# A change to a kernel

A Trainium2 kernel in raw Bass. Each change is traced through the code before it is run; then its result is given, and at the end why.

## The inputs

From the reference program:

~~~python
D_MODEL = 2048
BATCH = 1
SEQ = 256
DEPTH = 2
GRID_W = 64
CTX_LEN = 256
N_EVEN = (DEPTH + 1) // 2
N_ODD = DEPTH // 2
POOL_WINDOWS = (2, 4, 8, 16)
N_POOL = 4
POOL_W = D_MODEL // 2
POOL_GROUP = POOL_W // N_POOL
RWKV_W = D_MODEL // 2
RWKV_HEAD = 64
RWKV_HEADS = RWKV_W // RWKV_HEAD
LORA_W = 64
GN_EPS = 64e-5
ATT_HEADS = 16
HEAD_DIM = D_MODEL // ATT_HEADS
KV_HEADS = 4
GROUP = ATT_HEADS // KV_HEADS
ATT_W = ATT_HEADS * HEAD_DIM
KV_W = KV_HEADS * HEAD_DIM
AXIS_DIM = HEAD_DIM // 2
ROPE_THETA = 10000.0
Q_BLOCK = 128
EV_GATE_W = POOL_W + RWKV_W
EV_IN = POOL_W + 3 * RWKV_W + 4 * LORA_W + EV_GATE_W
EV_SPLITS = (POOL_W, POOL_W + RWKV_W, POOL_W + 2 * RWKV_W, POOL_W + 3 * RWKV_W,
             POOL_W + 3 * RWKV_W + 2 * LORA_W, POOL_W + 3 * RWKV_W + 4 * LORA_W)
OD_IN = ATT_W + 2 * KV_W + ATT_W
DEEPNORM_ALPHA = (2 * DEPTH) ** 0.25
DEEPNORM_BETA = (8 * DEPTH) ** -0.25
DEPTH_2 = 1
N_MEM = 256
D_MIX = D_MODEL
GROUP_W = D_MIX // 4
GLA_HEADS = 4
def setup_inputs(seed=0):
    out = dict(first_inputs(seed))
    for name, value in second_inputs(seed + 1).items():
        if name != "x":
            out[name + "_2"] = value
    return out
def setup_inputs(seed=0):
    import zlib
    import numpy as np
    out = dict(_drawn_inputs(seed))
    spreads = {}
    factors = {'c_ctx': 2.729,
     'mod_b': 8.0,
     'pool_scale': 8.0,
     'rw_mu_lora': 4.712,
     'rw_w2': 8.0,
     'rw_a0': 8.0,
     'rw_k_k': 8.0,
     'rw_k_a': 7.379,
     'rw_gn_g': 8.0,
     'rw_gn_b': 8.0,
     'q_norm_g': 8.0,
     'k_norm_g': 8.0,
     'gla_gk_b_2': 5.535,
     'gla_norm_g_2': 8.0,
     'hy_ffn_b1_2': 8.0,
     'hy_ffn_b2_2': 7.44,
     'hy_sin_freq_2': 8.0,
     'grp_norm_g_2': 4.238,
     'mem_norm_g_2': 8.0,
     'final_norm_g_2': 2.741}
    for name, (base, spread) in spreads.items():
        noise = np.random.default_rng([zlib.crc32(name.encode()), seed]).standard_normal(out[name].shape)
        drawn = base * np.exp(spread * noise) if base else spread * noise
        out[name] = __import__('jax').numpy.asarray(drawn.astype(out[name].dtype))
    for name, factor in factors.items():
        out[name] = (out[name] * factor).astype(out[name].dtype)
    return out
~~~

## The kernel

This version passes the check below. Parts that the changes do not touch are left out, as marked.

~~~python
from contextlib import ExitStack
import numpy as np
import concourse.bass as bass
from concourse import mybir
F32 = mybir.dt.float32
F32R = mybir.dt.float32r
ALU = mybir.AluOpType
ACT = mybir.ActivationFunctionType
AXX = mybir.AxisListType.X
P = 128
D = 2048
KT = D // P
T = 256
SEQ2 = 2 * T
HPS = 8
# ... lines 16 to 23 stand in the diff
ALPHA = 4.0 ** 0.25
C1 = -0.5 * float(np.exp(-0.5))
# ... lines 26 to 30 left out
EV_R, EV_K, EV_V, EV_WD, EV_AD, EV_G = 1024, 2048, 3072, 4096, 4224, 4352
# ... lines 32 to 34 left out
def _pack(parts):
    at, cols, off = {}, [], 0
    for name, a in parts:
        a = np.asarray(a, np.float64)
        full = np.zeros((P, a.shape[1]))
        full[: a.shape[0]] = a
        at[name] = (off, a.shape[1])
# ... lines 42 to 70 left out
        lo, hi = np.clip(t - w // 2, 0, T), np.clip(t - w // 2 + w, 0, T)
# ... lines 72 to 106 left out
    tt = pos / np.float32(T)
# ... lines 108 to 120 left out
VECS = [
# ... lines 122 to 130 left out
for _n, _, _w in VECS:
# ... lines 132 to 138 left out
    cols = [np.asarray(x[key], np.float32).reshape(-1, P).T for _, key, _ in VECS]
# ... lines 140 to 148 left out
MUL, ADD, SUB, POW = ALU.mult, ALU.add, ALU.subtract, ALU.pow
LAT, CTX = 0, 1
SHIFT, SCALE, GATE = 0, 1, 2
ENGINES = ("dve", "act", "pool", "pe")
class Turn:
    def __init__(self, items):
        self.items, self.n = items, 0
    def next(self):
        self.n += 1
        return self.items[(self.n - 1) % len(self.items)]
class Space:
    def __init__(self, ap, base, end):
        self.ap, self.at, self.end = ap, base, end
    def take(self, n):
        a, self.at = self.at, self.at + n
        assert self.at <= self.end, (self.at, self.end)
        return self.ap[:, a:a + n]
class Table:
    def __init__(self):
        self.named, self.counts, self.sems = {}, {}, {}
    def again(self, sems):
        self.counts, self.sems = {}, sems
    def at(self, *name):
        return self.named.get(name) or self.unknown(name)
# ... lines 173 to 176 left out
    def then_inc(self, sem, n):
        return self
class Eng:
    def __init__(self, e, table, sem):
        self.e, self.table, self.sem, self.had, self.tail = e, table, sem, {}, None
    def on(self, sem):
        self.sem = sem
    def n(self, *names, sem=None, by=1):
        s = sem or self.sem
        c = self.table.counts[s] = self.table.counts.get(s, 0) + by
        for name in names:
            self.table.named[name] = (s, c)
        if sem is None:
            self.tail = (s, c)
        return self.table.sems.get(s), by
    def here(self, *name):
        self.table.named[name] = self.tail
    def last(self):
        return self.tail
    def wait_ge(self, sem, count):
        if self.e is not None and self.had.get(sem, 0) < count:
            self.had[sem] = count
            self.e.wait_ge(self.table.sems[sem], count)
    def tt(self, o, a, b, op):
        return Nothing() if self.e is None else self.e.tensor_tensor(o, a, b, op)
    def ts(self, o, a, s1, s2, op0, op1=None):
        if self.e is None:
            return Nothing()
        return self.e.tensor_scalar(o, a, s1, None, op0) if op1 is None else self.e.tensor_scalar(o, a, s1, s2, op0, op1)
    def stt(self, o, a, s, b, op0, op1):
        return Nothing() if self.e is None else self.e.scalar_tensor_tensor(o, a, s, b, op0, op1)
# ... lines 208 to 223 left out
    def act(self, o, a, f, scale=1.0, bias=0.0, accum=None):
        if self.e is None:
            return Nothing()
        if accum is not None:
            return self.e.activation(o, a, f, bias=bias, scale=scale, accum_out=accum)
        return self.e.activation(o, a, f, bias=bias, scale=scale)
    def mm(self, o, l, r, start, stop):
        return Nothing() if self.e is None else self.e.matmul(o, l, r, start=start, stop=stop)
    def tr(self, o, a, ident):
        return Nothing() if self.e is None else self.e.transpose(o, a, ident)
    def dma(self, o, a):
        return Nothing() if self.e is None else self.e.dma_start(o, a)
class Piece:
    def __init__(self, slot, use, base, m, n, after):
        self.slot, self.use, self.base, self.m, self.n, self.after = slot, use, base, m, n, after
        self.name = (slot, use)
class Group:
    def __init__(self, act_, kt, tiles, w, c0, n, kind, args, done, is_feats, rot):
# ... lines 242 to 247 stand in the diff
        self.piece = None
        self.part, self.part_use = number % 3, number // 3
# ... lines 250 to 255 left out
def w_src(w, k0, nk, c0, n):
    return w.rearrange("(k p) n -> p k n", p=P)[:, k0:k0 + nk, c0:c0 + n]
# ... lines 258 to 261 left out
class Lane:
    def __init__(self, take):
        t = take
        self.r, self.v, self.kp, self.t1 = (t(256) for _ in range(4))
        self.AR = t(512).rearrange("p (c a t) -> p c a t", c=2, a=2)
        self.B, self.K = t(256), t(256)
        fd = t(512)
        self.BDf, self.KDf = fd[:, 0:256], fd[:, 256:512]
        self.Vt = t(256).rearrange("p (c h n) -> p c h n", c=2, h=2)
        self.S = [t(64), t(64)]
        self.dc = t(16)
        o = t(3584)
        q = lambda a: o[:, a:a + 256]
        self.rs, self.sq, self.k, self.lw, self.bc, self.ag, self.kk, self.bb = (q(256 * i) for i in range(8))
        self.BE = o[:, 2048:2560]
        self.E = o[:, 2560:3328]
        self.E3 = [self.E[:, 256 * i:256 * i + 256] for i in range(3)]
        self.E2D = q(3328)
        hc = lambda ap: ap.rearrange("p (h c a n) -> p h c a n", h=2, c=2, a=2)
        self.LR, self.KR = hc(o[:, 0:512]), hc(o[:, 512:1024])
        self.X = o[:, 1024:1536].rearrange("p (c h n) -> p c h n", c=2, h=2)
        self.Xf = o[:, 1024:1536]
        self.BKD = o[:, 1536:2048]
        self.BD = o[:, 1536:1792].rearrange("p (c h n) -> p c h n", c=2, h=2)
        self.KD = o[:, 1792:2048].rearrange("p (c h n) -> p c h n", c=2, h=2)
        self.Z = [o[:, a:a + 768].rearrange("p (c h x n) -> p c h x n", c=2, h=2, x=3) for a in (2048, 2816)]
        self.G, self.DI, self.Q = q(2048), q(2304), q(2560)
        self.y, self.yc, self.ysq = q(2816), q(3072), q(3328)
class Pair:
    def __init__(self, name, x, hi, k, R):
        self.name = name
        self.x = x.rearrange("p (k t) -> p k t", k=k)
        t = self.x.shape[2]
        four = lambda ap: [R(ap[:, i * t:(i + 4) * t]).rearrange("p (k t) -> p k t", k=4) for i in range(0, k, 4)]
        lo4, hi4 = four(x), four(hi)
        self.lo = [lo4[i // 4][:, i % 4, :] for i in range(k)]
        self.hi = [hi4[i // 4][:, i % 4, :] for i in range(k)]
    def cols(self, k, tl=None):
        c = slice(0, self.x.shape[2]) if tl is None else slice(tl * P, tl * P + P)
        return self.hi[k][:, c], self.lo[k][:, c]
class Mixed(Pair):
    def __init__(self, name, lo, hi, R):
        self.name, self.x = name, lo
        self.lo, self.hi = [R(a) for a in lo], [R(a) for a in hi]
    def cols(self, k, tl=None):
        c = slice(tl * P, tl * P + P)
        return self.hi[k][:, c], self.lo[k][:, c]
def layout(nc, ctx, I, out):
    M = Memory()
    M.I, M.out = I, out
    def sb(name, n):
        return ctx.enter_context(nc.sbuf_tensor(name, [P, n], F32))
# ... lines 314 to 317 left out
    M.bank = [ctx.enter_context(nc.psum_tensor(f"bank{i}", [P, 512], F32))[:] for i in range(2)]
    lanes = [ctx.enter_context(nc.psum_tensor(f"lane{i}", [P, 1536], F32))[:] for i in range(2)]
    M.bank += [a[:, 512 * i:512 * i + 512] for a in lanes for i in range(3)]
    M.pair = [a[:, 0:1024].rearrange("p (b n) -> p b n", b=2) for a in lanes]
    M.cm = sb("cm", cm_np.shape[1])[:]
    M.vec = sb("vec", NVEC)[:]
    M.vx = sb("vx", 16)[:]
    M.smod = sb("smod", KT * 32)[:]
    M.smv = M.smod.rearrange("p (k s) -> p k s", s=32)
    M.mrows = sb("mrows", 512)[:]
    M.modv = sb("modv", 192)[:]
    M.small = sb("small", 64)[:]
    M.st2 = sb("st2", 64)[:]
    M.ring = sb("ring", RING * PIECE)[:]
# ... lines 332 to 336 left out
    def R(ap):
# ... lines 338 to 341 left out
    at = lambda o, n: arena[:, o:o + n]
    XR = free_words - 3 * PIECE
# ... lines 344 to 346 left out
    M.R, M.at = R, at
# ... lines 348 to 350 left out
    M.C = C
    M.ident, M.nh = C("ident"), C("neghalf")
    M.SI = [M.cm[:, cm_at[f"sc{d}"][0]:cm_at[f"sc{d}"][0] + 128] for d in range(2)]
    M.vcol = lambda name, i: M.vec[:, VEC_AT[name][0] + i:VEC_AT[name][0] + i + 1]
    M.v0 = lambda n, w: M.vec[:, VEC_AT[n][0]:VEC_AT[n][0] + w]
    M.w0h, M.a0h, M.omka, M.ps_h = M.small[:, 0:16], M.small[:, 16:32], M.small[:, 32:40], M.small[:, 48:56]
    M.mv = [M.modv[:, 96 * l:96 * l + 96].rearrange("p (f s) -> p f s", s=2) for l in range(2)]
    M.mb = [M.vec[:, VEC_AT["mod_b"][0] + 48 * l:VEC_AT["mod_b"][0] + 48 * l + 48] for l in range(2)]
    def modcol(l, part, ft, side):
        i = 96 * l + (part * 16 + ft) * 2 + side
# ... lines 361 to 369 stand in the diff
    seg2 = lambda ap: ap.rearrange("p (s t) -> p s t", s=2)
    M.wd_p, M.ad_p = seg2(lraw[:, 0:516]), seg2(lraw[:, 516:1032])
    M.rkv = [[seg2(sp.take(516)) for _ in range(3)] for _ in range(2)]
    M.sg = [sp.take(512) for _ in range(2)]
    M.o_d = [lraw[:, 0:512], lraw[:, 512:1024]]
# ... lines 375 to 380 stand in the diff
    M.x_tm = sp.take(4 * D).rearrange("p (t n) -> p t n", t=4)
    mark_pool = sp.at
    M.cpool = sp.take(cp_np.shape[1])
    M.cnt = [M.cpool[:, cp_at[f"cnt{g}"][0]:cp_at[f"cnt{g}"][0] + T].unsqueeze(1).to_broadcast([P, 2, T]) for g in range(4)]
    M.poolw = sp.take(2048).rearrange("p (g k n) -> p g k n", g=4, k=2)
    M.mix = Mixed("mix", [at(mark_mix + k * SEQ2, SEQ2) if k < 8 else at(KT * SEQ2 + (k - 8) * SEQ2, SEQ2) for k in range(KT)],
                  [at(k * SEQ2, SEQ2) for k in range(KT)], R)
    PADW = 272
    M.pads = [sp.take(2 * PADW) for _ in range(8)]
    M.apad = [seg2(a) for a in M.pads]
    M.sums = [[seg2(sp.take(2 * PADW)) for _ in range(2)] for _ in range(2)]
    M.sgp = at(0, 8 * 512).rearrange("p (f t) -> p f t", f=8)
    assert sp.at + 2048 <= XR
    M.pooled = [[seg2(sp.take(512)) for _ in range(2)] for _ in range(2)]
    sp = Space(arena, mark_pool, XR)
    M.gbc = [sp.take(D) for _ in range(2)]
    M.lng, M.lnb = sp.take(D), sp.take(D)
    M.dtmp = sp.take(512)
    lnst = sp.take(128)
    M.lnq = [lnst[:, 32 * tl:32 * tl + 32] for tl in range(4)]
    M.h1l = Pair("h1l", at(0, 4096), at(4096, 4096), KT, R)
    M.h1c = Pair("h1c", at(8192, 4096), at(12288, 4096), KT, R)
    M.xk = M.x_tm[:, 2:4, :]
    sp = Space(arena, XK + 2 * D, XR)
    M.ksb = sp.take(4 * 512).rearrange("p (t n) -> p t n", t=4)
    M.vsb = sp.take(4 * 512).rearrange("p (t n) -> p t n", t=4)
    M.kT = sp.take(4 * 512).rearrange("p (h t) -> p h t", h=4)
    qsb_ = sp.take(2 * D)
    M.qsb = qsb_.rearrange("p (t n) -> p t n", t=2)
    M.rtmp = [sp.take(512) for _ in range(3)]
    M.crope = sp.take(cr_np.shape[1])
    M.rope = lambda nm, tl, x: M.crope[:, cr_at[nm][0] + tl * 64 + 32 * x:cr_at[nm][0] + tl * 64 + 32 * x + 32] \
        .unsqueeze(1).to_broadcast([P, 4, 32])
    M.qg, M.kg = sp.take(P), sp.take(P)
    M.st1 = sp.take(64)
    M.gtmp = [sp.take(T) for _ in range(2)]
    M.gF = Pair("gF", at(8192, 4096), qsb_, KT, R)
    M.qT = at(12288, 4096).rearrange("p (h t) -> p h t", h=16)
    M.pS = [at(16384 + 512 * i, 512) for i in range(4)]
    M.pT = [at(16384 + 2048 + 1024 * i, 1024).rearrange("p (k q) -> p k q", k=4) for i in range(2)]
    M.gb1 = at(XK + 2 * D, D)
    M.lng1, M.lnb1 = at(XK + 3 * D, D), at(XK + 4 * D, D)
    M.hF = Pair("hF", at(0, 4096), at(4096, 4096), KT, R)
    rtm_ = at(RT, 4096)
    M.rtm = rtm_.rearrange("p (t n) -> p t n", t=2)
    sp = Space(arena, M3, XR)
# ... lines 427 to 430 left out
    M.X_ = X_
    M.xcol = lambda name, tl: cx[:, cx_at[name][0] + tl:cx_at[name][0] + tl + 1]
    mark3 = sp.at
    M.mF = Pair("mF", at(MF, 4096), at(GAP, 4096), KT, R)
    gp = Space(arena, GAP, GAP + 4096)
    M.qk = gp.take(4 * T).rearrange("p (f t) -> p f t", f=4)
    M.vg = gp.take(2 * 1024).rearrange("p (t n) -> p t n", t=2)
    M.oacc = gp.take(2 * 512).rearrange("p (t n) -> p t n", t=2)
    M.lr = [sp.take(T) for _ in range(2)]
    M.gkw = [sp.take(T) for _ in range(2)]
    M.lrr = sp.take(64).rearrange("p (t n) -> p t n", t=2)
    M.glg = sp.take(P)
    M.gk, M.gab, M.gbc_ = sp.take(T), sp.take(T), sp.take(T)
    M.gx = sp.take(4 * T)
    M.gx4 = [M.gx[:, T * i:T * i + T] for i in range(4)]
    M.sts = M.gx.rearrange("p (c n) -> p c n", c=8)
    M.qe, M.kd = sp.take(T), sp.take(T)
    M.scm = sp.take(512).rearrange("p (x t) -> p x t", x=4)
    M.gdc = sp.take(8)
    M.uf = sp.take(4 * T).rearrange("p (g t) -> p g t", g=4)
    M.zq_, M.kz_, M.kdz_ = sp.take(2 * T), sp.take(2 * T), sp.take(512)
    M.zq = M.zq_.rearrange("p (h t) -> p h t", h=2)
    M.kz = M.kz_.rearrange("p (h t) -> p h t", h=2)
# ... lines 454 to 516 left out
def order_of_work():
    order = []
    def step(*s):
        order.append(s)
    fillings = [0] * NBANK
    def bank(turn):
        b = turn.next()
        fillings[b] += 1
# ... lines 525 to 541 stand in the diff
    def drain(gen):
        for _ in gen:
            pass
    def weave(main, fill, n=1):
        done = 0.0
        for w in main:
            done += n * (1 if w is None else w)
# ... lines 549 to 590 stand in the diff
        pair = lambda: [bank(p) for p in pair_turns[d]]
        step("shift", d, n, bank(t))
        yield WT[0]
        step("decay", d, n)
        yield WT[1]
# ... lines 596 to 618 left out
        by, bs = bank(t), pair()
# ... lines 620 to 629 left out
        yield WT[10]
        b = bank(t)
        step("gn_sum", d, n, b)
        yield WT[2]
        step("gn_root", d, n, b)
        yield WT[2]
# ... lines 636 to 686 stand in the diff
        return Group(act_, kt, [0, 1, 2, 3], w, c0, 512, kind, args, done, True, 0)
    chores = []
    def finish_chores():
        while chores:
            drain(chores.pop(0))
    def stream(groups, turn):
# ... lines 693 to 702 left out
        def prepare(u):
            g = u.group
            if u.half == 0:
                k0, m2 = u.whole
# ... lines 707 to 709 left out
        def products(u):
            g = u.group
            if u.k == 0:
                g.banks = [bank(turn) for _ in g.tiles]
            step("times_w", u)
            if u.k + u.m == g.kt:
                for b, f in zip(g.banks, g.tiles):
                    step(g.kind, b, f, *g.args)
                if g.done:
                    g.done()
# ... lines 720 to 980 left out
def sync_program(sp, M, order):
    I = M.I
    def fence(name):
        for e in ENGINES:
            sp.wait_ge(*sp.table.at("fence", name, e))
    def load(name, o, a):
        sp.dma(o, a).then_inc(*sp.n((name,), sem=f"ld_{name}", by=16))
    def start():
        load("cm", M.cm, I["k_main"])
        load("vec", M.vec, I["k_vec"])
    def load_piece(pc, w, l, k0, c0):
        if pc.after:
            sp.wait_ge(*sp.table.at(*pc.after))
        src = I[w][l] if l is not None else I[w]
# ... lines 995 to 1002 stand in the diff
                sp.wait_ge(*sp.table.at("rkv_free", hp - 2, e))
        for j, nm in enumerate(("rw_w2", "rw_a2")):
            sp.dma(M.lora[hp % 2][:, j, :], I[nm][:, hp * P:hp * P + P]) \
                .then_inc(*sp.n(("lora", hp), sem=f"ld_lora{hp % 2}", by=16))
    def load_pool():
        fence("first")
        sp.wait_ge(*sp.table.at("pads0"))
        for f in range(8):
            sp.wait_ge(*sp.table.at("spilled", 2 * f))
# ... lines 1012 to 1017 left out
    def pool_done():
# ... lines 1019 to 1021 left out
    def load_ln0():
# ... lines 1023 to 1025 left out
    def rope_load():
# ... lines 1027 to 1053 left out
    def load_fg():
        sp.wait_ge(*sp.table.at("gate_up_read"))
        load("fg", M.fg, row(I["final_norm_g_2"]))
    def finish(tl):
        for h in range(2):
            sp.wait_ge(*sp.table.at("result", tl, h))
            c = slice(1024 * h, 1024 * h + 1024)
# ... lines 1061 to 1067 stand in the diff
            take[s[0]](*s[1:])
def tensor_program(pe, M, order):
    at, C, ident = pe.table.at, M.C, M.ident
    def fresh(b):
        if b[1]:
            pe.wait_ge(*at("free", b[0], b[1] - 1))
# ... lines 1074 to 1077 left out
    def ring(pc):
        return M.ring[:, pc.base:pc.base + pc.m * pc.n].rearrange("p (k n) -> p k n", k=pc.m)
# ... lines 1080 to 1088 left out
    def mod(l, g, pc, k0, b):
# ... lines 1090 to 1098 left out
        i.then_inc(*pe.n(("emptied", *pc.name), ("full", *b)))
    def mod_col(l, g, b):
        fresh(b)
        pe.wait_ge(*at("cm"))
        pe.wait_ge(*at("mod_row", l, g))
# ... lines 1104 to 1120 stand in the diff
            for e in ("dve", "act", "pool"):
                pe.wait_ge(*at("unit_end", d, n - 1, e))
        fresh(b)
        r, cols = slice(64 * d, 64 * d + 64), slice(seg * T, seg * T + T)
# ... lines 1125 to 1129 left out
        pe.mm(bk[:, 256:512], M.lora[hp % 2][r, 1, :], M.ta[r, cols], True, True).then_inc(*pe.n(("full", *b)))
# ... lines 1131 to 1136 left out
    def kk_sum(d, n, b):
# ... lines 1138 to 1143 left out
    def keys(d, n, b):
# ... lines 1145 to 1148 left out
    def turn_AV(d, n, b):
        s = M.lane[d]
        turn4(b, [s.AR[:, 0, 0, :], s.AR[:, 1, 0, :], s.v[:, 0:P], s.v[:, P:2 * P]], ("v", d, n), ("A", d, n))
    def P_LR(d, n, bp):
# ... lines 1153 to 1270 left out
    def state(d, n, i, by, bs):
        s, seg = M.lane[d], n % 2
# ... lines 1273 to 1288 left out
    def centre(d, n, by, b):
# ... lines 1290 to 1298 left out
    def read_out(d, n, b):
        pe.wait_ge(*at("gn_rs", d, n))
        spread(M.lane[d], b)
        pe.here("unit_end", d, n, "pe")
# ... lines 1303 to 1309 stand in the diff
        pe.on("pe_rest")
    def times_w(u):
        g = u.group
        hi, lo = (a[:, 0:u.m * g.n].rearrange("p (k n) -> p k n", k=u.m) for a in M.parts[u.part])
# ... lines 1314 to 1316 left out
        pe.wait_ge(*at("w", u.number))
        end = u.k + u.m == g.kt
# ... lines 1319 to 1542 left out
    def ff_go():
        pe.here("ff", "pe")
# ... lines 1545 to 1551 stand in the diff
        to_mix, fn_channels, fn_tokens, sc_sum, sc_out, x3_done, hy_one, hy_two, hy_taps, hy_filter, hy_rows, hy_there,
        hy_back, kv_done, x_scores, x_turned, x_values, ff_go, load_fg, fence)}
# ... lines 1554 to 1556 left out
def vector_program(v, M, order):
# ... lines 1558 to 1566 left out
    def own():
        v.wait_ge(*v.last())
    def start():
        v.on("dve_even")
        v.zero(M.smod).then_inc(*v.n())
        for i, cv in enumerate(("c", "c_ctx")):
            v.wait_ge(*at("mod_tanh", i))
            v.ts(M.vx, M.vx, 0.5, 0.5, MUL, ADD).then_inc(*v.n())
# ... lines 1575 to 1577 left out
        v.ts(M.w0h, M.v0("w0", 16), 0.5, None, MUL).then_inc(*v.n())
        v.ts(M.a0h, M.v0("a0", 16), 0.5, None, MUL).then_inc(*v.n())
# ... lines 1580 to 1599 stand in the diff
            v.wait_ge(*at("lora_in", j))
            dv = dst.rearrange("p (s t) -> p s t", s=2)
            for d in range(2):
# ... lines 1603 to 1606 left out
                v.tt(dv[r], nb, u, SUB).then_inc(*v.n())
                own()
                v.stt(dv[r], dv[r], M.vec[r, m0:m0 + 1], u, MUL, ADD).then_inc(*v.n(("shifted", j), ("ta",)))
    def gate_in(hp, b):
# ... lines 1611 to 1613 left out
    def shift(d, n, b):
        hp, seg = divmod(n, 2)
# ... lines 1616 to 1624 left out
    def decay(d, n):
# ... lines 1626 to 1723 left out
    def state(d, n, i, by, bs):
        s, seg = M.lane[d], n % 2
# ... lines 1726 to 1738 left out
    def centre(d, n, by, b):
# ... lines 1740 to 1748 left out
    def read_out(d, n, b):
# ... lines 1750 to 1753 left out
        v.ts(s.yc, s.yc, M.vcol("gn_g", d * 8 + hp), M.vcol("gn_b", d * 8 + hp), MUL, ADD).then_inc(*v.n())
        own()
        v.tt(M.o_d[d][:, seg * T:seg * T + T], s.yc, s.t1, ADD).then_inc(*v.n(("o", d, n)))
        v.here("unit_end", d, n, "dve")
    def combine(hp):
        for d in range(2):
# ... lines 1760 to 1766 stand in the diff
        fence("first")
# ... lines 1768 to 1770 left out
        v.ts(M.ps_h, M.v0("pool_scale", 8), 0.5, None, MUL).then_inc(*v.n(("ps_h",)))
    def split_w(u):
        hi, lo = (a[:, 0:u.m * u.group.n].rearrange("p (k n) -> p k n", k=u.m) for a in M.parts[u.part])
        pc = u.piece
# ... lines 1775 to 1777 left out
    def split(name, k):
        p = M.pairs[name]
        v.wait_ge(*at("hi", name, k))
        v.tt(p.lo[k], p.x[:, k, :] if name != "mix" else p.x[k], p.hi[k], SUB).then_inc(*v.n((name, k)))
# ... lines 1782 to 2259 left out
    def finish(tl):
# ... lines 2261 to 2268 left out
        for h in range(2):
# ... lines 2270 to 2276 stand in the diff
        gl_scores, gl_states, gl_out, gl_norm, us_in, uf_in, local_ready, fn_channels, fn_tokens, sc_conv, sc_root, sc_out,
# ... lines 2278 to 2282 left out
def scalar_program(a, M, order):
# ... lines 2284 to 2290 left out
    def own():
        a.wait_ge(*a.last())
    def copied(b, dst, *names, scale=1.0):
        full(b)
        a.act(dst, M.bank[b[0]][:, 0:dst.shape[-1]], ACT.Copy, scale=scale).then_inc(*a.n(("free", *b), *names))
    def start():
        a.on("act_even")
        a.wait_ge(*at("vec"))
        for i, cv in enumerate(("c", "c_ctx")):
            if i:
                a.wait_ge(*at("mod_s", 0))
# ... lines 2302 to 2316 stand in the diff
        full(b)
        a.wait_ge(*at("zero_lora"))
        a.act((M.wd_p, M.ad_p)[j][:, :, 1:257], seg2(M.bank[b[0]]), ACT.Copy).then_inc(*a.n(("free", *b), ("lora_in", j)))
    def lora_shift():
        a.wait_ge(*at("shifted", 0))
        a.act(M.tw, M.tw, ACT.Tanh).then_inc(*a.n(("tw",)))
    def rkv_in(hp, i, b):
# ... lines 2324 to 2328 left out
        a.act(M.rkv[hp % 2][i][:, :, 1:257], seg2(M.bank[b[0]]), ACT.Copy).then_inc(*a.n(("free", *b), ("rkv", hp, i)))
# ... lines 2330 to 2336 stand in the diff
        if n:
# ... lines 2338 to 2341 left out
        a.act(s.lw, M.bank[b[0]][:, 0:256], ACT.Tanh, scale=0.5, bias=M.w0h[:, w:w + 1]).then_inc(*a.n(("lw", d, n)))
        a.act(s.ag, M.bank[b[0]][:, 256:512], ACT.Tanh, scale=0.5, bias=M.a0h[:, w:w + 1]) \
            .then_inc(*a.n(("free", *b), ("ag_in", d, n)))
    def decay(d, n):
# ... lines 2346 to 2352 left out
    def turn_AV(d, n, b):
# ... lines 2354 to 2358 left out
    def double(d, n, i, bp):
# ... lines 2360 to 2364 left out
    def KV(d, n, b):
# ... lines 2366 to 2369 left out
    def turn_BK(d, n, b):
# ... lines 2371 to 2373 left out
    def centre(d, n, by, b):
# ... lines 2375 to 2379 left out
    def read_out(d, n, b):
# ... lines 2381 to 2383 left out
    def spill_out(i, b):
# ... lines 2385 to 2395 left out
    def split_w(u):
        hi = M.parts[u.part][0][:, 0:u.m * u.group.n].rearrange("p (k n) -> p k n", k=u.m)
        pc = u.piece
        src = M.ring[:, pc.base:pc.base + pc.m * pc.n].rearrange("p (k n) -> p k n", k=pc.m)[:, u.half:u.half + u.m, :]
        a.wait_ge(*at("loaded", *pc.name))
        if u.number >= 3:
            a.wait_ge(*at("used", u.number - 3))
        a.act(hi, src, ACT.Copy).then_inc(*a.n(("w_hi", u.number)))
    def split(name, k, *waits):
        p = M.pairs[name]
        for w in waits:
# ... lines 2407 to 2413 stand in the diff
    def pool_done():
# ... lines 2415 to 2427 left out
    def rope_load():
# ... lines 2429 to 2431 left out
    def h1(name, ft, b):
        p, side = M.pairs[name], LAT if name == "h1l" else CTX
# ... lines 2434 to 2436 left out
        a.act(p.x[:, ft, :], M.bank[b[0]][:, 0:T], ACT.Identity, scale=M.modcol(1, SCALE, ft, side),
              bias=M.modcol(1, SHIFT, ft, side)).then_inc(*a.n(("h1_even", name, ft)))
# ... lines 2439 to 2688 left out
    def ff_gate(b, f, n):
# ... lines 2690 to 2695 left out
        a.act(M.ftmp[f % 2], M.bank[b[0]][:, 0:T], ACT.Tanh, scale=0.5).then_inc(*a.n(("ff_tanh", c)))
    def ff_up(b, f, n):
# ... lines 2698 to 2704 stand in the diff
        fn_channels, fn_tokens, uh_in, add_x, hy_one, hy_two, hy_taps, hy_sides, hy_filter, hy_rows, hy_there, hy_norm,
        mem_done, kf_in, vr_in, kv_done, xq_in, xq_done, x_scores, x_turned, x_values, ff_go, ff_gate, ff_up, fence)}
    take["split"] = split_step
# ... lines 2708 to 2710 left out
def pool_program(g, M, order):
# ... lines 2712 to 2727 left out
    def shift(d, n, b):
        hp, seg = divmod(n, 2)
# ... lines 2730 to 2890 left out
def program(nc, I, out):
    with ExitStack() as ctx:
# ... lines 2893 to 2899 left out
        table.again({s: ctx.enter_context(nc.semaphore(f"s_{s}")) for s in table.counts})
# ... lines 2901 to 2942 left out
~~~

## The check

Each version is built for the chip and then run in the instruction-level simulator with its race detector on. The run must end, and the outputs must be finite and agree with the reference within bounds. A version can fail by a data race, a semaphore race, a deadlock, NaN or inf, wrong values, a read of memory that it has not written, or a refusal by the build. The simulator fills memory that was never written with NaN and refuses most reads of bytes that still belong to an earlier tile.

## Change 1, to the kernel above

~~~diff
--- before.py
+++ after.py
@@ -16,8 +16,8 @@
 NBANK = 8
 RING = 3
 LAG = 1
-WT = (2, 3, 1, 2, 1, 1, 0, 1, 1, 1, 1, 1)
-BIG = (2, 3)
+WT = (1.5, 2.5, 1.5, 2.5, 0.5, 0.5, 0, 0.75, 0.5, 0.5, 1, 1)
+MOD_SHARE = 0.1
 CHORES = (3, 1)
 ATT = (1.3, 1.0, 0.3)
 PIECE = 2048
@@ -242,6 +242,13 @@
         self.act, self.kt, self.tiles, self.w, self.c0, self.n = act_, kt, tiles, w, c0, n
         self.kind, self.args, self.done, self.feats, self.rot = kind, args, done, is_feats, rot
         self.banks = None
+class Sum:
+    def __init__(self, c0, kind, *args):
+        self.c0, self.kind, self.args, self.bank = c0, kind, args, None
+class Blocks:
+    def __init__(self, number, piece, off, last, blocks):
+        self.number, self.piece, self.off, self.last, self.blocks = number, piece, off, last, blocks
+        self.part = number % 3
 class Unit:
     def __init__(self, group, k, m, half, last_half, number):
         self.group, self.k, self.m, self.half, self.last_half, self.number = group, k, m, half, last_half, number
@@ -361,9 +368,10 @@
         return M.modv[:, i:i + 1]
     M.modcol = modcol
     sp = Space(arena, 0, free_words)
-    M.hT = sp.take(KT * SEQ2).rearrange("p (k t) -> p k t", k=KT)
-    M.mix_r = sp.take(8 * SEQ2).rearrange("p (k t) -> p k t", k=8)
-    mark_mix = sp.at
+    M.h0 = Pair("h0", sp.take(KT * SEQ2), sp.take(KT * SEQ2), KT, R)
+    M.hT = M.h0.x
+    mark_mix = KT * SEQ2 + 8 * SEQ2
+    M.mix_r = at(KT * SEQ2, 8 * SEQ2).rearrange("p (k t) -> p k t", k=8)
     M.lora = [sp.take(256).rearrange("p (j n) -> p j n", j=2) for _ in range(2)]
     lraw = sp.take(2 * 516)
     M.tw, M.ta = sp.take(512), sp.take(512)
@@ -375,6 +383,8 @@
     M.lane = [Lane(sp.take), Lane(sp.take)]
     M.stage = [sp.take(512) for _ in range(2)]
     M.spill = nc.dram_tensor("spill", [16, P, 512], F32, kind="Internal").ap()
+    M.spill_mix = nc.dram_tensor("spill_mix", [8, P, 512], F32, kind="Internal").ap()
+    assert sp.at <= XR, (sp.at, XR)
     M.parts = [(R(at(XR + i * PIECE, PIECE // 2)), R(at(XR + i * PIECE + PIECE // 2, PIECE // 2))) for i in range(3)]
     sp.at = mark_mix
     M.mix_p = sp.take(8 * SEQ2).rearrange("p (k t) -> p k t", k=8)
@@ -525,17 +535,16 @@
         return b, fillings[b] - 1
     slot_turn = Turn(list(range(RING)))
     slot_use = {}
-    slot_base = {0: 0, 1: PIECE, 2: 2 * PIECE, "h0": (RING - 1) * PIECE, "h1": (RING - 1) * PIECE + PIECE // 2}
-    half_turn = Turn(["h0", "h1"])
-    after_switch = {}
-    def piece(w, l, k0, m, c0, n, half=False):
-        s = half_turn.next() if half else slot_turn.next()
+    def stretch(turn, m, n):
+        s = turn.next()
         u = slot_use[s] = slot_use.get(s, -1) + 1
-        pc = Piece(s, u, slot_base[s], m, n, after_switch.pop(s, None) or (("emptied", s, u - 1) if u else None))
+        return Piece(s, u, s * PIECE, m, n, ("emptied", s, u - 1) if u else None)
+    def piece(w, l, k0, m, c0, n, turn=slot_turn):
+        pc = stretch(turn, m, n)
         step("load_piece", pc, w, l, k0, c0)
         return pc
     turn_all = Turn(list(range(8)))
-    big_turn, side_turn = Turn([0]), Turn([1])
+    ev_turn, mod_turn = Turn([0]), Turn([1])
     pair_turns = [[Turn([2]), Turn([3])], [Turn([5]), Turn([6])]]
     unit_turns = [Turn([4]), Turn([7])]
     st_turn, aux = Turn([0, 1, 2, 3, 4]), Turn([5, 6, 7])
@@ -549,42 +558,59 @@
             while done >= 1:
                 done -= 1
                 next(fill, None)
-    def modulation(l, turn, first, last, half=False):
-        for g in range(first, last):
-            b = bank(turn)
-            nk = 2 if half else 4
-            for k0 in range(0, KT, nk):
-                pc = piece("mod_w", l, k0, nk, g * 512, 512, half)
-                step("mod", l, g, pc, k0, b)
-                yield 1
-            step("mod_row", l, g, b)
-            yield 1
-            step("mod_col", l, g, bank(turn))
-    def product(k0, c0, turn, half, evac, *args):
-        b = bank(turn)
-        nk = PIECE // P // (2 if half else 1)
-        for k in range(0, KT, nk):
-            pc = piece("ev_w_in", None, k, nk, c0, P, half)
-            for j in range(nk):
-                step("ev_in", pc, j, k + j, b)
-                if k + j == KT - 1:
-                    step(evac, *args, b)
-                yield 1
+    numbers = [0]
+    def blocks(pc, off, last, bl):
+        numbers[0] += 1
+        u = Blocks(numbers[0] - 1, pc, off, last, bl)
+        step("ev_split", u)
+        return u
+    def ev_blocks(u, turn):
+        for j, (sm, k) in enumerate(u.blocks):
+            if k == 0:
+                sm.bank = bank(turn)
+            step("ev_times", u, j)
+            if k == KT - 1:
+                step(sm.kind, *sm.args, sm.bank)
+                if sm.kind == "lora_in" and sm.args[0] == 1:
+                    step("lora_shift")
+            yield k == KT - 1
+    def loaded(turn, k0, m, sums):
+        pc = stretch(turn, m, P * len(sums))
+        step("load_blocks", pc, k0, m, [sm.c0 for sm in sums])
+        return pc
+    def bigs_of(hp):
+        return [Sum(c0 + P * hp, "rkv_in", hp, i) for i, c0 in enumerate((EV_R, EV_K, EV_V))] \
+            + [Sum(EV_G + 1024 + P * hp, "gate_in", hp)]
     step("start")
-    first = modulation(0, turn_all, 0, 8)
-    for _ in range(12):
-        next(first)
-    step("load_xT")
-    drain(first)
-    step("h0")
-    drain(product(0, EV_WD, big_turn, False, "lora_in", 0))
-    drain(product(0, EV_AD, big_turn, False, "lora_in", 1))
-    step("lora_shift")
-    def big(hp):
-        for i, c0 in enumerate((EV_R, EV_K, EV_V)):
-            yield from product(0, c0 + P * hp, big_turn, False, "rkv_in", hp, i)
-        step("load_lora", hp)
-        yield from product(0, EV_G + 1024 + P * hp, big_turn, False, "gate_in", hp)
+    firsts = [Sum(EV_WD, "lora_in", 0), Sum(EV_AD, "lora_in", 1)] + bigs_of(0)
+    first_turn, first_mod = Turn([2, 3, 4, 5, 6, 7]), Turn([0, 1])
+    def first_blocks(q, pcs):
+        rows_ = lambda sums: [(sm, 4 * q + k) for sm in sums for k in range(4)]
+        us = [blocks(pcs[0], 0, True, rows_(firsts[0:2])), blocks(pcs[1], 0, False, rows_(firsts[2:4])),
+              blocks(pcs[1], 1024, True, rows_(firsts[4:6]))]
+        for u in us:
+            yield from ev_blocks(u, first_turn)
+    now = iter(())
+    for q in range(4):
+        step("load_xT", q)
+        if q:
+            now = first_blocks(q - 1, [loaded(slot_turn, 4 * q - 4, 4, firsts[0:2]), loaded(slot_turn, 4 * q - 4, 4, firsts[2:6])])
+        pcs = [(g, k0, piece("mod_w", 0, k0, 4, g * 512, 512)) for g in (q, 4 + q) for k0 in range(0, KT, 4)]
+        for g, k0, pc in pcs:
+            if k0 == 0:
+                b = bank(first_mod)
+            step("mod", 0, g, pc, k0, b)
+            next(now, None)
+            if k0 == KT - 4:
+                step("mod_row", 0, g, b)
+            next(now, None)
+            next(now, None)
+            if k0 == KT - 4:
+                step("mod_col", 0, g, bank(first_mod))
+        drain(now)
+        step("h0", q)
+    drain(first_blocks(3, [loaded(slot_turn, 12, 4, firsts[0:2]), loaded(slot_turn, 12, 4, firsts[2:6])]))
+    step("load_lora", 0)
     def unit(d, hp, seg):
         n = 2 * hp + seg
         t = unit_turns[d]
@@ -636,51 +662,105 @@
         step("read_out", d, n, b)
         yield WT[11]
     made, combined = [0], [-1]
-    def side_work():
-        after_switch["h0"] = after_switch["h1"] = ("emptied", 2, slot_use[2])
-        yield from modulation(0, side_turn, 8, 12, half=True)
-        yield from modulation(1, side_turn, 0, 12, half=True)
-        for i in range(16):
-            yield from product(0, P * (i // 2) + (EV_G if i % 2 else 0), side_turn, True, "spill_out", i)
-    def bigs():
-        for hp in range(1, HPS):
-            while combined[0] < hp - 2:
-                yield 0
-            for _ in big(hp):
-                yield 1
-            made[0] = hp
+    ring_ev, ring_mod = Turn([0, 1]), Turn([2])
+    def modulations():
+        todo = [(l, g, k0) for l, g in [(0, g) for g in range(8, 12)] + [(1, g) for g in range(12)] for k0 in range(0, KT, 4)]
+        nxt = None
+        for i, (l, g, k0) in enumerate(todo):
+            pc = nxt or piece("mod_w", l, k0, 4, g * 512, 512, ring_mod)
+            if k0 == 0:
+                b = bank(mod_turn)
+            step("mod", l, g, pc, k0, b)
+            if i + 1 < len(todo):
+                l_, g_, k_ = todo[i + 1]
+                nxt = piece("mod_w", l_, k_, 4, g_ * 512, 512, ring_mod)
+            yield False
+            if k0 == KT - 4:
+                step("mod_row", l, g, b)
+                yield False
+                step("mod_col", l, g, bank(mod_turn))
+    big_sums = [(hp, sm) for hp in range(1, HPS) for sm in bigs_of(hp)]
+    spills = [Sum(P * (i // 2) + (EV_G if i % 2 else 0), "spill_out", i) for i in range(16)]
+    def products():
+        ready_ = []
+        def more():
+            if big_sums and combined[0] >= big_sums[0][0] - 2:
+                hp, sm = big_sums.pop(0)
+                if sm.kind == "gate_in":
+                    step("load_lora", hp)
+            elif spills:
+                hp, sm = None, spills.pop(0)
+            else:
+                return
+            pc = loaded(ring_ev, 0, KT, [sm])
+            for h in range(2):
+                ready_.append((hp, sm, pc, h))
+        split_ = []
+        while True:
+            while len(split_) < 3:
+                if not ready_:
+                    more()
+                if not ready_:
+                    break
+                hp, sm, pc, h = ready_.pop(0)
+                split_.append((hp, blocks(pc, 1024 * h, h == 1, [(sm, 8 * h + k) for k in range(8)])))
+            if not split_:
+                if not big_sums:
+                    return
+                yield False
+                continue
+            hp, u = split_.pop(0)
+            for end in ev_blocks(u, ev_turn):
+                if end and hp is not None and u.blocks[0][0].kind == "gate_in":
+                    made[0] = hp
+                yield end
+    sources = [products(), modulations()]
+    share = [0.0, 0.0]
+    def fill(n):
+        share[0] += n
+        while share[0] >= 1 and sources:
+            share[0] -= 1
+            share[1] += MOD_SHARE
+            i = 0
+            if share[1] >= 1:
+                share[1] -= 1
+                i = len(sources) - 1
+            end = next(sources[i], None)
+            if end is None:
+                sources.pop(i)
+            if end:
+                return
     def lane(d):
         for hp in range(HPS):
             while made[0] < hp:
-                next(ahead, None)
-            yield from unit(d, hp, 0)
-            yield from unit(d, hp, 1)
+                fill(1)
+            for seg in range(2):
+                for i, w in enumerate(unit(d, hp, seg)):
+                    if i == 4 and d == 1 and seg == 0 and hp:
+                        step("spill_mix", hp - 1)
+                    yield w
             if d == 1:
+                if hp == HPS - 1:
+                    while sources:
+                        share[0] = 2
+                        fill(0)
+                    step("ev_done")
                 step("combine", hp)
                 combined[0] = hp
-    slot_turn.items = [0, 1]
-    side = side_work()
-    drain(big(0))
-    ahead = bigs()
     lanes = [lane(0), lane(1)]
-    rounds = n = 0
+    rounds = 0
     while lanes[0] or lanes[1]:
+        w = 0
         for d in range(2):
             if lanes[d] is None or (d == 1 and rounds < LAG):
                 continue
-            w = next(lanes[d], None)
-            if w is None:
+            x = next(lanes[d], None)
+            if x is None:
                 lanes[d] = None
-            for _ in range(w or 0):
-                n += 1
-                if n * BIG[0] % BIG[1] >= BIG[0] or next(ahead, 0) == 0:
-                    next(side, None)
+            w += x or 0
+        fill(w)
         rounds += 1
-    drain(side)
     step("first_done")
-    slot_turn.items = [0, 1, 2]
-    after_switch[2] = ("side_done",)
-    numbers = [0]
     def rows(act_, kt, tiles, w, c0, n, kind, args=(), done=None, rot=0):
         return Group(act_, kt, tiles, w, c0, n, kind, args, done, False, rot)
     def feats(act_, kt, w, c0, kind, args=(), done=None):
@@ -995,8 +1075,22 @@
         src = src[0] if len(src.shape) == 3 else src
         dst = M.ring[:, pc.base:pc.base + pc.m * pc.n].rearrange("p (k n) -> p k n", k=pc.m)
         sp.dma(dst, w_src(src, k0, pc.m, c0, pc.n)).then_inc(*sp.n(("loaded", *pc.name), sem=f"ring_{pc.slot}", by=16))
-    def load_xT():
-        load("xT", M.hT, I["k_xT"])
+    def load_xT(q):
+        load(f"xT{q}", M.hT[:, 4 * q:4 * q + 4, :], I["k_xT"][:, 4 * q:4 * q + 4, :])
+    def load_blocks(pc, k0, m, cols):
+        if pc.after:
+            sp.wait_ge(*sp.table.at(*pc.after))
+        for i, c0 in enumerate(cols):
+            dst = M.ring[:, pc.base + i * m * P:pc.base + (i + 1) * m * P].rearrange("p (k n) -> p k n", k=m)
+            sp.dma(dst, w_src(I["ev_w_in"], k0, m, c0, P)).then_inc(*sp.n(("loaded", *pc.name), sem=f"ring_{pc.slot}", by=16))
+    def spill_mix(hp):
+        sp.wait_ge(*sp.table.at("mixr", hp))
+        sp.dma(M.spill_mix[hp], M.sg[hp % 2]).then_inc(*sp.n(("mix_out", hp), sem=f"mix_out{hp % 2}", by=16))
+    def ev_done():
+        sp.wait_ge(*sp.table.at("ev_done"))
+        for hp in range(HPS - 1):
+            sp.wait_ge(*sp.table.at("mix_out", hp))
+            load(f"mixb{hp}", M.mix_r[:, hp, :], M.spill_mix[hp])
     def load_lora(hp):
         if hp >= 2:
             for e in ENGINES:
@@ -1061,7 +1155,7 @@
             sp.dma(M.out[0, tl * P:tl * P + P, c], M.xk[:, tl, c]).then_inc(*sp.n(("stored",), sem="stored", by=16))
         if tl == 1:
             sp.wait_ge(*sp.table.at("stored"))
-    take = {f.__name__: f for f in (start, load_piece, load_xT, load_lora, load_pool, pool_done, load_ln0, rope_load,
+    take = {f.__name__: f for f in (start, load_piece, load_xT, load_blocks, spill_mix, ev_done, load_lora, load_pool, pool_done, load_ln0, rope_load,
                                     load_ln1, load_mix, hy_load, load_skip, load_mem, load_fg, finish)}
     for s in order:
         if s[0] in take:
@@ -1104,17 +1198,23 @@
         for f in range(4):
             i = pe.mm(M.bank[b[0]][:, 2 * f:2 * f + 2], M.mrows[:, f * P:f * P + P], C("pick"), True, True)
         i.then_inc(*pe.n(("full", *b)))
-    def ev_in(pc, j, k, b):
+    def ev_times(u, j):
+        sm, k = u.blocks[j]
+        hi, lo = (a[:, j * P:j * P + P] for a in M.parts[u.part])
+        o = M.bank[sm.bank[0]]
         if k == 0:
-            fresh(b)
-        pe.wait_ge(*at("h0", "dve"))
-        pe.wait_ge(*at("h0", "act"))
-        pe.wait_ge(*at("loaded", *pc.name))
-        i = pe.mm(M.bank[b[0]], ring(pc)[:, j, :], M.hT[:, k, :], k == 0, k == KT - 1)
-        if k == KT - 1:
-            i.then_inc(*pe.n(("emptied", *pc.name), ("full", *b)))
-        elif j == pc.m - 1:
-            i.then_inc(*pe.n(("emptied", *pc.name)))
+            fresh(sm.bank)
+        pe.wait_ge(*at("w", u.number))
+        pe.wait_ge(*at("h0", k // 4))
+        pe.mm(o, hi, M.h0.hi[k], k == 0, False)
+        pe.mm(o, hi, M.h0.lo[k], False, False)
+        i = pe.mm(o, lo, M.h0.hi[k], False, k == KT - 1)
+        names = [("full", *sm.bank)] if k == KT - 1 else []
+        if j == len(u.blocks) - 1:
+            names.append(("used", u.number))
+        if names:
+            i.then_inc(*pe.n(*names))
+            pe.here("ev_done")
     def shift(d, n, b):
         hp, seg = divmod(n, 2)
         if n:
@@ -1303,7 +1403,6 @@
     def combine(hp):
         pe.here("rkv_free", hp, "pe")
     def first_done():
-        pe.here("side_done")
         fence("first")
         for i in range(16):
             pe.wait_ge(*at("spilled", i))
@@ -1545,7 +1644,7 @@
     def load_fg():
         pe.here("gate_up_read")
     take = {f.__name__: f for f in (
-        start, mod, mod_col, ev_in, shift, kk_sum, keys, turn_AV, P_LR, KR, double, KV,
+        start, mod, mod_col, ev_times, shift, kk_sum, keys, turn_AV, P_LR, KR, double, KV,
         turn_BK, solve, QY, GH, state, centre, gn_sum, read_out,
         combine, first_done, times_w, pool_mix, pool_done, gate_row, rope_load, h1, h1_done, v_rows, k_turned, q_turned,
         scores, p_turned, values, attended, rms, rms_turned, lr_turned, gla_ready, gl_gate, gl_scores, gl_states, gl_out,
@@ -1580,20 +1679,26 @@
         v.ts(M.omka, M.v0("k_a", 8), -1.0, 1.0, MUL, ADD).then_inc(*v.n(("derived",)))
     def mod_col(l, g, b):
         full(b)
-        v.tt(M.mv[l][:, 4 * g:4 * g + 4, :], M.bank[b[0]][:, 0:8].rearrange("p (f s) -> p f s", s=2),
-             M.mb[l][:, 4 * g:4 * g + 4].unsqueeze(2).to_broadcast([P, 4, 2]), ADD).then_inc(*v.n(("free", *b), ("mod", l, g)))
-        if g == 7:
-            own()
-            v.ts(M.mv[l][:, 16:32, :], M.mv[l][:, 16:32, :], 1.0, None, ADD).then_inc(*v.n(("mod", l, g)))
-    def h0():
-        v.wait_ge(*at("xT"))
-        v.wait_ge(*at("mod", 0, 7))
-        for ft in range(KT):
-            for seg in range(2):
-                if (ft + seg) % 2 == 0:
-                    h, side = M.hT[:, ft, seg * T:(seg + 1) * T], (CTX, LAT)[seg]
-                    v.ts(h, h, M.modcol(0, SCALE, ft, side), M.modcol(0, SHIFT, ft, side), MUL, ADD) \
-                        .then_inc(*v.n(("h0", "dve")))
+        o, bias = M.mv[l][:, 4 * g:4 * g + 4, :], M.mb[l][:, 4 * g:4 * g + 4].unsqueeze(2).to_broadcast([P, 4, 2])
+        row_ = M.bank[b[0]][:, 0:8].rearrange("p (f s) -> p f s", s=2)
+        if 4 <= g < 8:
+            v.stt(o, row_, 1.0, bias, ADD, ADD).then_inc(*v.n(("free", *b), ("mod", l, g)))
+        else:
+            v.tt(o, row_, bias, ADD).then_inc(*v.n(("free", *b), ("mod", l, g)))
+    def h0(q):
+        v.wait_ge(*at(f"xT{q}"))
+        own()
+        for ft in range(4 * q, 4 * q + 4):
+            h = M.hT[:, ft, T:2 * T]
+            v.ts(h, h, M.modcol(0, SCALE, ft, LAT), M.modcol(0, SHIFT, ft, LAT), MUL, ADD).then_inc(*v.n(("h0_lat", ft)))
+        for ft in range(4 * q, 4 * q + 4):
+            v.wait_ge(*at("h0_hi", ft))
+            v.tt(M.h0.lo[ft], M.hT[:, ft, :], M.h0.hi[ft], SUB).then_inc(*v.n(("h0", q)))
+    def ev_split(u):
+        hi, lo = M.parts[u.part]
+        v.wait_ge(*at("w_hi", u.number))
+        v.tt(lo, M.ring[:, u.piece.base + u.off:u.piece.base + u.off + 1024], hi, SUB) \
+            .then_inc(*v.n(("w", u.number), *([("emptied", *u.piece.name)] if u.last else [])))
     def lora_shift():
         v.wait_ge(*at("zero_lora"))
         for j, (src, dst) in enumerate(((M.wd_p, M.tw), (M.ad_p, M.ta))):
@@ -1760,7 +1865,11 @@
             v.wait_ge(*at("o", d, 2 * hp + 1))
         v.tt(M.o_d[0], M.o_d[0], M.o_d[1], ADD).then_inc(*v.n())
         own()
-        v.stt(M.mix_r[:, hp, :], M.o_d[0], 0.5, M.sg[hp % 2], MUL, MUL).then_inc(*v.n(("mixr", hp)))
+        dst = M.sg[hp % 2]
+        if hp == HPS - 1:
+            v.wait_ge(*at("ev_done"))
+            dst = M.mix_r[:, hp, :]
+        v.stt(dst, M.o_d[0], 0.5, M.sg[hp % 2], MUL, MUL).then_inc(*v.n(("mixr", hp)))
         v.here("rkv_free", hp, "dve")
         own()
     def first_done():
@@ -2270,7 +2379,7 @@
             c_ = slice(1024 * h, 1024 * h + 1024)
             v.stt(M.xk[:, tl, c_], M.xk[:, tl, c_], r, M.fg[:, c_], MUL, MUL).then_inc(*v.n(("result", tl, h)))
     take = {f.__name__: f for f in (
-        start, mod_col, h0, lora_shift, gate_in, shift, decay, kk_sum, kk_root, keys, P_LR, KR, double, QY, GH, state, centre,
+        start, mod_col, h0, ev_split, lora_shift, gate_in, shift, decay, kk_sum, kk_root, keys, P_LR, KR, double, QY, GH, state, centre,
         gn_root, read_out, combine, first_done, split_w, split, pool, pool_mix, pool_done, gate_diag, add_first, rope_load,
         norm0, h1, h1_done, to_q, to_k, to_v, k_rows, v_rows, q_rows, hn_square, hn_gain, hn_turn, hn_turned, hn_done, scores,
         values, gate_heads, add_second, attended, norm1, rms, rms_turned, vg_in, gla_ready, gl_gate, gl_decay, gl_keys,
@@ -2302,15 +2411,23 @@
             a.act(M.vx, M.v0(cv, 16), ACT.Tanh, scale=0.5).then_inc(*a.n(("mod_tanh", i)))
     def mod_row(l, g, b):
         copied(b, M.mrows, ("mod_row", l, g))
-    def h0():
-        a.wait_ge(*at("xT"))
-        a.wait_ge(*at("mod", 0, 7))
-        for ft in range(KT):
-            for seg in range(2):
-                if (ft + seg) % 2:
-                    h, side = M.hT[:, ft, seg * T:(seg + 1) * T], (CTX, LAT)[seg]
-                    a.act(h, h, ACT.Identity, scale=M.modcol(0, SCALE, ft, side), bias=M.modcol(0, SHIFT, ft, side)) \
-                        .then_inc(*a.n(("h0", "act")))
+    def h0(q):
+        a.wait_ge(*at(f"xT{q}"))
+        a.wait_ge(*at("mod", 0, q))
+        a.wait_ge(*at("mod", 0, 4 + q))
+        for ft in range(4 * q, 4 * q + 4):
+            h = M.hT[:, ft, 0:T]
+            a.act(h, h, ACT.Identity, scale=M.modcol(0, SCALE, ft, CTX), bias=M.modcol(0, SHIFT, ft, CTX)).then_inc(*a.n())
+        for ft in range(4 * q, 4 * q + 4):
+            own()
+            a.wait_ge(*at("h0_lat", ft))
+            a.act(M.h0.hi[ft], M.hT[:, ft, :], ACT.Copy).then_inc(*a.n(("h0_hi", ft)))
+    def ev_split(u):
+        a.wait_ge(*at("loaded", *u.piece.name))
+        if u.number >= 3:
+            a.wait_ge(*at("used", u.number - 3))
+        a.act(M.parts[u.part][0], M.ring[:, u.piece.base + u.off:u.piece.base + u.off + 1024], ACT.Copy) \
+            .then_inc(*a.n(("w_hi", u.number)))
     def seg2(ap):
         return ap.rearrange("p (s t) -> p s t", s=2)
     def lora_in(j, b):
@@ -2330,7 +2447,7 @@
     def gate_in(hp, b):
         full(b)
         if hp >= 2:
-            a.wait_ge(*at("mixr", hp - 2))
+            a.wait_ge(*at("mix_out", hp - 2))
         a.act(M.sg[hp % 2], M.bank[b[0]], ACT.Tanh, scale=0.5).then_inc(*a.n(("gate_tanh", hp)))
     def shift(d, n, b):
         s, w = M.lane[d], d * 8 + n // 2
@@ -2407,7 +2524,7 @@
             a.wait_ge(*at(*w))
         a.act(p.hi[k], p.x[k] if name == "mix" else p.x[:, k, :], ACT.Copy).then_inc(*a.n(("hi", name, k)))
     def split_step(name, k):
-        split(name, k, *([("mixp", k) if k < 8 else ("mixr", 7)] if name == "mix" else []))
+        split(name, k, *([("mixp", k) if k < 8 else ("mixr", 7) if k == KT - 1 else (f"mixb{k - 8}",)] if name == "mix" else []))
     def pool(ft):
         a.wait_ge(*at(f"sg{ft}"))
         a.act(M.mix_p[:, ft, :], M.sgp[:, ft, :], ACT.Tanh, scale=0.5).then_inc(*a.n(("pool_tanh", ft)))
@@ -2698,7 +2815,7 @@
         c = 4 * n + f
         split("ff", c, ("ff_u", c))
     take = {f.__name__: f for f in (
-        start, mod_row, h0, lora_in, lora_shift, rkv_in, gate_in, shift, decay, turn_AV, double, KV, turn_BK, solve, centre, read_out,
+        start, mod_row, h0, ev_split, lora_in, lora_shift, rkv_in, gate_in, shift, decay, turn_AV, double, KV, turn_BK, solve, centre, read_out,
         combine, spill_out, first_done, split_w, pool, pool_done, gate_row, rope_load, norm0, h1, h1_done, to_q, to_k, to_v,
         k_rows, v_rows, q_rows, hn_square, hn_scale, k_turned, q_turned, scores, p_turned, gate_heads, attended, norm1, rms,
         rms_turned, lr_in, lr_turned, qk_in, vg_in, gla_ready, gl_gate, gl_decay, gl_scores, gl_norm, to_mix, us_in, uf_in,
~~~

### Trace

1. The diff, in order.
 - Constants: `WT` keeps 12 entries, `BIG` goes, `MOD_SHARE` comes.
 - `Sum` and `Blocks` are added.
 - Layout: `h0` becomes a pair (x and lo at words 0..8192, hi at 8192..16384), `mix_r` moves onto hi[0..7], `spill_mix` is DRAM.
 - Order: slots 0, 1, 2 only, no half slots; blocks go through `M.parts`; `products`, `modulations`, `fill`, `lane`; `numbers` is no longer reset.
 - Sync: `load_xT(q)`, `load_blocks`, `spill_mix`, `ev_done`.
 - Tensor: `ev_times` replaces `ev_in`; `side_done` goes.
 - Vector and Scalar: `mod_col`, `h0(q)`, `ev_split`, `combine`, `gate_in`, `split_step`.

2. Layout. `mark_mix` = 8192 + 4096 = 12288, equal to the old `sp.at` after `hT` and `mix_r`. The first stage is 16384 (h0) + 512 (lora) + 1032 + 1024 + 3096 (rkv) + 1024 (sg) + 2 × 6544 (lanes) + 1024 (stage) = 37184 words, before anything unprinted. `XR` rests on `free_words`, `cm` and `NVEC`, which are left out, so the total against the limit cannot be formed. The new assert checks it at build time.

3. Ring slots in the first phase. With q = 1, sync receives `load_xT`, load_blocks A and B, then eight `mod_w` pieces at once on three slots. Can this lock? For q = 0 the eight pieces use slots 0,1,2,0,1,2,0,1. A then takes slot 2, B slot 0, piece 0 slot 1, piece 1 slot 2 (waits for A emptied). PE runs `mod` on piece 0, whose slot was emptied by a q = 0 `mod`. The first `next(now)` issues the three `ev_split` steps, which need only A, B and `used` of the previous trio. Vector empties A, and piece 1 loads. The queue drains.

4. `load_blocks` puts up to four DMAs on one semaphore `ring_{slot}`, 16 each. Can a wait pass on a mixture? `("loaded", *pc.name)` is renamed to the last count, so the wait needs the sum of all of them. The next use increments only after `pc.after`. The Trainium skill's DMA page warns that a shared count can pass early when a later transfer fills it; here every transfer counted is one that is waited for.

5. Block addressing. B has m = 4 and four columns: stretches at 0, 512, 1024, 1536. Unit 1 takes offset 0 with sums 2 and 3, unit 2 takes offset 1024 with sums 4 and 5, and block j sits at j·128. A single sum with m = 16 gives halves 8h + k at 1024·h. Both agree with `rows_` and `u.blocks`. There are 24 yields per quarter against 3 × 8 `next(now)` calls.

6. `parts` reuse. `ev_split` on Scalar waits for `used(number - 3)`. Vector waits for `w_hi`, PE for `w`. `products` holds three units, pops one and runs it wholly, then issues the next split: unit 3 needs used(0), already issued. `used` comes with the last block of a unit, after all reads of hi and lo. Since `numbers` continues, the later `split_w` waits on existing names.

7. Emptied by Vector alone, although Scalar reads the ring too? Vector's subtraction follows `w_hi`, so Scalar's read is complete. `u.last` falls on the second half, and Vector's queue is strict FIFO.

8. PSUM. `firsts` occupy banks 2..7, one accumulation group per bank across four quarters; modulation alternates 0 and 1. No quadrant of these banks holds two open groups. `k == 0` starts with hi·hi and the two other products follow without start, as the skill's PSUM rules want. Later ev uses bank 0 and modulation bank 1, with `fresh` waiting for the previous free.

9. `h0(q)`. SHIFT needs g = q and SCALE g = 4 + q; both `mod_col` steps precede it. Scalar names both; Vector's `own()` waits on its latest increment, and its queue is FIFO. The new `stt(o, row_, 1.0, bias, ADD, ADD)` has one PSUM tensor input, which is legal. Scalar writes the CTX half, waits on itself and on `h0_lat`, and writes hi; Vector waits for `h0_hi` and writes lo over x exactly in place. PE waits for `("h0", k // 4)`, which resolves to the fourth increment. For q = 3, `first_blocks(3)` follows `h0(3)`.

10. `mrows` is overwritten by `mod_row` for the next g without a named wait on `mod_col`. `copied` calls `full(b)`, filled by matmuls issued after `mod_col(g)` on PE; matmuls complete in program order, so the read is over.

11. `sg` and `spill_mix`. `combine(hp)` writes `sg[hp % 2]` in place; the DMA waits for `mixr`; `gate_in(hp)` waits for `mix_out(hp - 2)`. Could `gate_in(hp)` be issued before `spill_mix(hp - 2)` and lock? Products of hp start only after `combine(hp - 2)` and gate_in comes with the last block of four products of 16 blocks, after 63 yields. The spill stands at index 4 of the next unit, about five rounds of two lanes, or some 15 units of weight. Lane 0 has already obtained `made`, so lane 1 does no filling loop there. The spill comes first.
 Semaphore `mix_out{hp%2}` has one transfer in flight at a time, since hp + 2 passes through `gate_in`.

12. `mix_r` over hi[0..7]. The last lane drains `sources`, then issues `ev_done`, then `combine(7)`. Sync waits for PE's last `here("ev_done")` and `mix_out(0..6)`, then loads `mixb0..6`. Vector waits for `ev_done` before writing `mix_r[7]`. `split_step` waits for `mixb{k-8}` for k = 8..14 and `mixr 7` for k = 15. Spill 6 is issued in unit 7, so nothing is missing. Mix hi[8..] at 4096..8192 covers old h0 lo, whose last PE read is also before `ev_done`.

13. Generators. `lane 0` at hp needs `combined >= hp - 2`; lane 1 is one round behind, so it holds. `products` returns only with both lists empty; `modulations` prefetches slot 2 after the `mod` that empties it. `load_lora(hp)` waits for `rkv_free(hp - 2)`, emitted by an earlier combine. Removed `side_done` and `after_switch` are covered by the ordinary emptied chain, because slots no longer change shape.

14. One operand stays open: `load_piece` has `src = src[0] if len(src.shape) == 3 else src`, while `load_blocks` hands `I["ev_w_in"]` straight to the two-dimensional `rearrange`. If that input keeps a leading axis of 1, the build stops. `I[nm][:, hp * P:...]` for `rw_w2` shows that at least some inputs arrive flattened; the lines that make `I` are left out.

15. Weighing. Every traced wait points to an earlier step or to a count that is reached. The riskiest new access is the reload of `mix_r` over h0 hi, closed by `sp.wait_ge(*sp.table.at("ev_done"))`. The remaining risks are the rank of `ev_w_in` and the space assert, neither shown to fail. The forecast is that the version passes, with a build refusal as the likeliest alternative.

Verdict before the run: it passes the check (chance of passing: 75 in 100).

### Result

The version passed the check.

## Why change 1 passed

A near version deadlocked:

~~~text
DeadlockException: Deadlock detected!
simulate(): machine quiescent with 50 timeline(s) still parked — deadlock:
  core 0 I-1260: parked on SemWait { wait: SyncWait { sync_type: semaphore, id: 162, ant_name: Some("s_act_even"), wait_mode: sem_ge_imm, wait_value: Some(13), wait_reg: None }, receive_overhead_ns: 7 }
  core 0 I-12966: parked on SemWait { wait: SyncWait { sync_type: semaphore, id: 162, ant_name: Some("s_act_even"), wait_mode: sem_ge_imm, wait_value: Some(60), wait_reg: None }, receive_overhead_ns: 8 }
[cut]
~~~

From that version to this one:

~~~diff
--- before.py
+++ after.py
@@ -594,8 +594,7 @@
     for q in range(4):
         step("load_xT", q)
-        pcs = [(q, k0, piece("mod_w", 0, k0, 4, q * 512, 512)) for k0 in range(0, KT, 4)]
         if q:
             now = first_blocks(q - 1, [loaded(slot_turn, 4 * q - 4, 4, firsts[0:2]), loaded(slot_turn, 4 * q - 4, 4, firsts[2:6])])
-        pcs += [(4 + q, k0, piece("mod_w", 0, k0, 4, (4 + q) * 512, 512)) for k0 in range(0, KT, 4)]
+        pcs = [(g, k0, piece("mod_w", 0, k0, 4, g * 512, 512)) for g in (q, 4 + q) for k0 in range(0, KT, 4)]
         for g, k0, pc in pcs:
             if k0 == 0:
~~~

The fragile place is the queue order on the sync engine at `q = 1`. At `q = 0` the eight `mod_w` pieces take slots 0,1,2,0,1,2,0,1. Here the `loaded(...)` calls precede `pcs = [...]`, so A takes slot 2, B slot 0, and the next two pieces slots 1 and 2. Piece 1 waits for A to be emptied. That needs `ev_split` only, because Vector's subtraction in that split gives A's `emptied`. The wait can be met.

In the near version the four pieces of group `q` come first, in slots 2,0,1,2, and A takes slot 0. A then waits for `emptied` of the second piece. PE gives that in that piece's `mod`, which is queued behind the `ev_times` steps issued by `next(now, None)` after the first `mod`. Those wait for `("w", 0)`, which needs A. The circle is A, split, `ev_times`, second `mod`, A.

The message shows waits on `s_act_even` for 13 and 60. Likely one is Vector waiting for `w_hi`, which Scalar cannot give until A is loaded; the message names no engine. The rule comes from the code: each queue is served in order, and a load must not wait for a release queued behind its own consumer.

On a chip. No chip run of this version is shown, and a pass in the simulator leaves that open.

The trace in hindsight. The forecast was right. Step 3 decided it: it gave the slots as A in 2, B in 0, piece 0 in 1 and piece 1 in 2, and found that piece 1 needs only the split of A. It did not try the reverse order, which is the one that hangs. Recounted: 24 yields against 24 `next(now)` calls, 37184 words, 63 yields before `gate_in`. Step 2 rested on left-out lines (`free_words`, `cm`), as did step 14 (the rank of `ev_w_in`). The pass settles both doubts: the assert holds and the direct `rearrange` builds.

To carry over. When a change merges two load streams into one ring, list the loads in issue order with their slots, and check that no load waits for a release that its consumer's queue holds behind a use of that same load.
